# A change to a kernel

A Trainium2 kernel in raw Bass. Each change is traced through the code before it is run; then its result is given, and at the end why.

## The inputs

From the reference program:

~~~python
D_MODEL = 1024
BATCH = 1
SEQ = 512
DEPTH = 1
HEAD_DIM = 128
DN_HEADS = D_MODEL // 256
DN_WIDTH = DN_HEADS * HEAD_DIM
CONV_WIDTH = 4
CHUNK = 64
SWA_GROUPS = ((128, 1), (512, 4), (2048, 16))
N_GROUPS = 3
SWA_HEADS = D_MODEL // 256
SWA_WIDTH = SWA_HEADS * HEAD_DIM
ROPE_DIM = HEAD_DIM // 4
ROPE_THETA = 500000.0
N_BRANCHES = 2
EPS = 1e-6
NEG_INF = -1e30
IN_SIZES = (3 * DN_WIDTH, DN_WIDTH, DN_HEADS, DN_HEADS,
            N_GROUPS * SWA_WIDTH, N_GROUPS * SWA_WIDTH, N_GROUPS * SWA_WIDTH, SWA_WIDTH,
            N_BRANCHES * D_MODEL)
IN_COLS = sum(IN_SIZES)
DEPTH_2 = 2
N_MEM = 256
GRID_W = 64
Q_BLOCK = 128
NEG_INF_2 = -1e30
D_FF = 2816
MLA_HEADS = 8
MLA_Q_LORA = 256
MLA_KV_LORA = 128
MLA_NOPE = 64
MLA_ROPE = 32
MLA_QK = MLA_NOPE + MLA_ROPE
MLA_V = 64
ROPE_THETA_2 = 10000.0
SWA_HEADS_2 = 4
SWA_KV_HEADS = 2
SWA_GROUP = SWA_HEADS_2 // SWA_KV_HEADS
SWA_DH = 64
SWA_WINDOW = 128
NA_HEADS = 4
NA_DH = 64
NA_KR = 8
NA_KC = 16
MEM_HEADS = 4
def setup_inputs(seed=0):
    out = dict(first_inputs(seed))
    for name, value in second_inputs(seed + 1).items():
        if name != "x":
            out[name + "_2"] = value
    return out
def setup_inputs(seed=0):
    import zlib
    import numpy as np
    out = dict(_drawn_inputs(seed))
    spreads = {}
    factors = {'norm_w': 3.901,
     'dn_dt_bias': 8.0,
     'dn_norm_w': 5.719,
     'q_norm_w': 8.0,
     'k_norm_w': 8.0,
     'ffn1_norm_2': 4.515,
     'mla_q_norm_2': 6.844,
     'mla_kv_norm_2': 3.129,
     'mla_q_gain_2': 6.515,
     'mla_k_gain_2': 6.236,
     'swa_q_gain_2': 8.0,
     'swa_k_gain_2': 8.0,
     'swa_sink_2': 6.525,
     'na_q_gain_2': 8.0,
     'na_k_gain_2': 8.0,
     'mem_norm_x_2': 8.0,
     'mem_norm_m_2': 8.0,
     'mem_q_gain_2': 8.0,
     'mem_k_gain_2': 8.0,
     'ffn2_norm_2': 7.004}
    for name, (base, spread) in spreads.items():
        noise = np.random.default_rng([zlib.crc32(name.encode()), seed]).standard_normal(out[name].shape)
        drawn = base * np.exp(spread * noise) if base else spread * noise
        out[name] = __import__('jax').numpy.asarray(drawn.astype(out[name].dtype))
    for name, factor in factors.items():
        out[name] = (out[name] * factor).astype(out[name].dtype)
    return out
~~~

## The kernel

This version passes the check below. Parts that the changes do not touch are left out, as marked.

~~~python
from contextlib import ExitStack, contextmanager
import numpy as np
import concourse.bass as bass
from concourse import mybir
F32 = mybir.dt.float32
F32R = mybir.dt.float32r
ALU = mybir.AluOpType
ACT = mybir.ActivationFunctionType
AX = mybir.AxisListType
P = 128
T = 512
TT = T // P
D = 1024
KT = D // P
EPS = 1e-6
# ... lines 16 to 19 left out
NH = 4
CONV = 4
CHUNK = 64
WINDOWS = ((128, 1), (512, 4), (2048, 16))
NG = 3
ROPE1 = HD // 4
LAYERS = 2
NMEM = 256
# ... lines 28 to 30 left out
MLA_HEADS, NOPE, ROPE2, MLA_V = 8, 64, 32, 64
QK2 = NOPE + ROPE2
DH = 64
SWA_WINDOW = 128
NA_KR, NA_KC = 8, 16
GRP = ((0, 512), (512, 256), (768, 256))
class Tally:
    def __init__(self, credit):
        self.credit, self.count, self.turn, self.per = credit, {}, None, {}
# ... lines 40 to 45 left out
    def ready(self, s, k=1):
        self.count.setdefault((s.name, "ready"), self.credit.get(s.name, 0))
        return self._next((s.name, "ready"), k)
    def passed(self, s, value):
        self.count[(s.name, "ready")] = value
    def free(self, s, k=1):
        return self._next((s.name, "free"), k)
    @contextmanager
    def loop(self, engine, n, ready=(), free=()):
        per = {(s.name, "ready"): k for s, k in ready} | {(s.name, "free"): k for s, k in free}
        for s, _ in ready:
            self.count.setdefault((s.name, "ready"), self.credit.get(s.name, 0))
        before = {k: self.count.get(k, 0) for k in per}
        with engine.Fori(0, n) as turn:
            self.turn, self.per = turn, per
            yield turn
            self.turn, self.per = None, {}
        for k, moved in per.items():
            assert self.count.get(k, 0) - before[k] == moved, (k, self.count.get(k, 0) - before[k], moved)
            self.count[k] = before[k] + n * moved
class Scope:
    def __init__(self, nc, ctx, part, credit):
        self.nc, self.ctx, self.part, self.credit, self.sems = nc, ctx, part, credit, {}
    def sb(self, name, *shape, dtype=F32, ctx=None):
        ctx = self.ctx if ctx is None else ctx
        return ctx.enter_context(self.nc.sbuf_tensor(f"{self.part}_{name}", [P, *shape], dtype))
# ... lines 72 to 77 left out
def psum_banks(nc, ctx):
    return [ctx.enter_context(nc.psum_tensor(f"bank{i}", [P, 512], F32)) for i in range(8)]
def spread(ap, n):
    return ap.unsqueeze(2).to_broadcast([ap.shape[0], ap.shape[1], n])
class Shared:
    def __init__(self, nc, sc, banks, xT, ones, own_h=True):
        self.nc, self.banks, self.xT, self.ones = nc, banks, xT, ones
        self.ring = sc.sb("weight_ring", RING, SLOT)
        if own_h:
            self.hT = sc.sb("hT", KT, T)
        self.sq = sc.sb("squares", 2, T)
        self.rstd = sc.sb("rstd", T)
        self.w_full = [sc.sem(f"w_full{i}") for i in range(RING)]
        self.strip_done = sc.sem("strip_done", RING)
        self.squared = sc.sem("squared")
        self.sum_mm = sc.sem("sum_mm", 2)
        self.ln_done = sc.sem("ln_done")
        self.rstd_done = sc.sem("rstd_done")
        self.h_done = sc.sem("h_done")
        self.x_done = sc.sem("x_done", 2)
        self.act_done = sc.sem("act_done", 2)
        self.silu_done = sc.sem("silu_done")
def load_strip(e, seen, sh, at, src):
    slot = at % RING
    e.wait_ge(sh.strip_done, seen.free(sh.strip_done))
    width = src.shape[-1]
    e.dma_start(sh.ring[:, slot, 0:width], src).then_inc(sh.w_full[slot], 16)
    return at + 1
# ... lines 106 to 109 left out
def norm_act(e, seen, sh, src, width=T, tiles=KT, mean=D, wait_x=True, rstd=None):
# ... lines 111 to 117 left out
    e.activation(rstd[:, 0:width], sh.banks[7][:, 0:width], ACT.Ln, scale=1.0 / mean,
                 bias=EPS).then_inc(sh.ln_done, 1)
    e.wait_ge(sh.ln_done, seen.ready(sh.ln_done))
    e.activation(rstd[:, 0:width], rstd[:, 0:width], ACT.Exp, scale=-0.5).then_inc(sh.rstd_done, 1)
def norm_pe(e, seen, sh, width=T, tiles=KT):
# ... lines 123 to 126 left out
def norm_dve(e, seen, sh, src, out, gain, done, width=T, tiles=KT):
# ... lines 128 to 160 left out
class Halves:
    def __init__(self, sc, ctx_ffn):
        self.w_hi, self.w_lo = sc.sb("w_hi", 2, SLOT, dtype=F32R), sc.sb("w_lo", 2, SLOT, dtype=F32R)
        self.tmp = sc.sb("unsplit", 2, T)
        ffn = lambda name, n: sc.sb(name, n, T, dtype=F32R, ctx=ctx_ffn)
        self.h_hi, self.h_lo = ffn("h_hi", KT), ffn("h_lo", KT)
        self.a_hi, self.a_lo = ffn("act_hi", FT), ffn("act_lo", FT)
        self.w_hi_done = sc.sem("w_hi_done")
        self.w_lo_done = sc.sem("w_lo_done")
        self.h_ready = sc.sem("h_ready")
        self.h_hi_done = sc.sem("h_hi_done")
        self.a_ready = sc.sem("act_ready")
        self.a_hi_done = sc.sem("act_hi_done")
# ... lines 174 to 297 left out
class Jobs:
    def __init__(self, sc):
        self.g = sc.sb("gained", 2, T)
        self.sq = sc.sb("job_squares", 2, T)
        self.rs = sc.sb("job_rstd", 2, T)
        self.tmp = sc.sb("rope_tmp", T)
        self.squared = sc.sem("job_squared")
        self.gained = sc.sem("job_gained", 2)
        self.summed = sc.sem("job_summed", 2)
        self.lned = sc.sem("job_lned")
        self.rstd = sc.sem("job_rstd_done", 2)
        self.roped = sc.sem("job_roped")
        self.rotated = sc.sem("job_rotated")
        self.rot_read = sc.sem("job_rot_read", 1)
        self.done = sc.sem("job_done", 2)
def jobs_pe(e, seen, sh, jb, at, jobs):
    banks = sh.banks
    for j in range(len(jobs) + 1):
        if j < len(jobs):
            job = jobs[j]
# ... lines 318 to 327 left out
        if j > 0:
            job, b = jobs[j - 1], (j - 1) % 2
# ... lines 330 to 342 left out
def jobs_act(e, seen, sh, jb, jobs):
    for j in range(len(jobs) + 1):
        if j < len(jobs):
            job = jobs[j]
            r0, rn = job["rows"]
            w = job["width"]
            e.wait_ge(sh.strip_done, seen.ready(sh.strip_done, len(job["parts"])))
            e.wait_ge(jb.summed, seen.free(jb.summed))
            e.activation(jb.sq[r0:r0 + rn, j % 2, 0:w], sh.banks[j % 2][r0:r0 + rn, 0:w],
                         ACT.Square).then_inc(jb.squared, 1)
        if j > 0:
            job, b = jobs[j - 1], (j - 1) % 2
            w = job["width"]
            e.wait_ge(jb.summed, seen.ready(jb.summed))
            e.wait_ge(jb.done, seen.free(jb.done))
            e.activation(jb.rs[:, b, 0:w], sh.banks[2 + b][:, 0:w], ACT.Ln, scale=job["scale"],
                         bias=EPS).then_inc(jb.lned, 1)
            e.wait_ge(jb.lned, seen.ready(jb.lned))
            e.activation(jb.rs[:, b, 0:w], jb.rs[:, b, 0:w], ACT.Exp, scale=-0.5).then_inc(jb.rstd, 1)
def jobs_dve(e, seen, sh, jb, jobs):
    for j in range(len(jobs) + 1):
        if j < len(jobs):
            job = jobs[j]
# ... lines 366 to 368 left out
            e.wait_ge(jb.done, seen.free(jb.done))
            e.tensor_scalar(jb.g[r0:r0 + rn, j % 2, 0:w], sh.banks[j % 2][r0:r0 + rn, 0:w],
                            job["gain"][r0:r0 + rn, :], None, ALU.mult).then_inc(jb.gained, 1)
        if j > 0:
            job, b = jobs[j - 1], (j - 1) % 2
# ... lines 374 to 392 left out
            dest, dn = job["dest"]
            e.tensor_tensor(dest[0:dn, 0:w], jb.g[0:dn, b, 0:w], jb.rs[0:dn, b, 0:w],
                            ALU.mult).then_inc(jb.done, 1)
def jobs_loop(sh, jb, at, jobs):
    n = len(jobs)
    strips = sum(len(j["parts"]) for j in jobs)
    own = sum(j.get("rope") == "own" for j in jobs)
    pe_rope = sum(j.get("rope") == "pe" for j in jobs)
    slots = {}
    for i in range(strips):
        slots[(at + i) % RING] = slots.get((at + i) % RING, 0) + 16
    pe_r = [(sh.w_full[s], k) for s, k in slots.items()] + [(jb.squared, n)] + ([(jb.gained, n)] if pe_rope else [])
    pe_f = [(jb.gained, n), (jb.rstd, n)] + ([(jb.rot_read, pe_rope)] if pe_rope else [])
    act_r = [(sh.strip_done, strips), (jb.summed, n), (jb.lned, n)]
    act_f = [(jb.summed, n), (jb.done, n)]
    dve_r = [(jb.squared, n), (jb.gained, n), (jb.rstd, n)]
    if own or pe_rope:
        dve_r.append((jb.roped, 3 * own + 2 * pe_rope))
    if pe_rope:
# ... lines 412 to 426 stand in the diff
        self.maxstep = sc.sem("at_maxstep")
        self.exped = sc.sem("at_exped", 2)
        self.turned = sc.sem("at_turned")
        self.pt_done = sc.sem("at_pt_done", 2)
        self.pv_done = sc.sem("at_pv_done", 2)
        self.sunk = sc.sem("at_sunk")
        self.recip = sc.sem("at_recip")
        self.o_done = sc.sem("at_o_done", len(o_banks))
# ... lines 435 to 437 left out
def attn_pe(e, seen, sh, at_, units, ident):
# ... lines 439 to 441 left out
    def scores(u):
        for q, k, nk, bias in units[u]["segs"]:
# ... lines 444 to 446 left out
            e.matmul(banks[b][:, 0:nk], q, k, start=True, stop=True).then_inc(at_.scored, 1)
# ... lines 448 to 460 left out
    def values(u):
# ... lines 462 to 464 left out
        if unit["first"]:
            e.wait_ge(at_.o_done, seen.free(at_.o_done))
# ... lines 467 to 485 left out
def attn_act(e, seen, sh, at_, units, sink=None):
# ... lines 487 to 489 left out
    def exps(u):
        unit = units[u]
        nk = sum(s[2] for s in unit["segs"])
# ... lines 493 to 497 left out
        e.activation(at_.p[:, u % 2, 0:nk], src, ACT.Exp, bias=at_.nm[:, s:s + 1],
                     accum_out=at_.sums[:, s:s + 1]).then_inc(at_.exped, 1)
# ... lines 500 to 511 left out
    if sink is not None:
        for h, col in enumerate(sink):
            e.activation(at_.es[:, h * TT:(h + 1) * TT], at_.nm[:, h * TT:(h + 1) * TT], ACT.Exp,
                         bias=col).then_inc(at_.sunk, 1)
    copies(len(units) - 1)
def attn_dve(e, seen, sh, at_, units, finish, sink=None):
    banks = sh.banks
    seg = [0]
    def maxima(u):
        unit = units[u]
        nk = sum(s[2] for s in unit["segs"])
# ... lines 523 to 540 left out
        if sink is None:
            e.tensor_reduce(at_.nm[:, s:s + 1], src, AX.X, ALU.max, negate=True).then_inc(at_.maxed, 1)
        else:
            e.tensor_reduce(at_.mx[:, s:s + 1], src, AX.X, ALU.max).then_inc(at_.maxstep, 1)
            e.wait_ge(at_.maxstep, seen.ready(at_.maxstep))
            e.tensor_scalar(at_.nm[:, s:s + 1], at_.mx[:, s:s + 1], sink[unit["slot"] // TT], -1.0,
                            ALU.max, ALU.mult).then_inc(at_.maxed, 1)
    def store(n_units, ob, slots, out, dv):
        e.wait_ge(at_.pv_done, seen.ready(at_.pv_done, n_units))
        ns = len(slots)
# ... lines 551 to 557 stand in the diff
        e.wait_ge(at_.recip, seen.ready(at_.recip))
        for h in range(ns // TT):
            o = banks[at_.ob[ob]][:, h * TT * dv:(h + 1) * TT * dv].rearrange("p (t d) -> p t d", t=TT)
            r = spread(at_.rec[:, slots[0] + h * TT:slots[0] + (h + 1) * TT], dv)
            x = e.tensor_tensor(out(h), o, r, ALU.mult)
        x.then_inc(at_.o_done, 1)
    for u in range(len(units)):
# ... lines 565 to 570 left out
def attn_loop(at_, units, n_store, sinks=0):
    n = len(units)
    segs = sum(len(u["segs"]) for u in units)
    ch = sum(len(chunks(u)) for u in units)
    bias = units[0]["segs"][0][3] is not None
    pe_r = [(at_.exped, n), (at_.pt_done, ch)]
    pe_f = [(at_.exped, n), (at_.pt_done, ch), (at_.o_done, n_store)] + ([(at_.biased, segs)] if bias else [])
    act_r = [(at_.maxed, n), (at_.turned, ch)]
    act_f = [(at_.pv_done, n)]
    dve_r = [(at_.scored, segs), (at_.pv_done, n), (at_.recip, n_store * (2 if sinks else 1))]
    if bias:
        dve_r.append((at_.biased, segs))
    if sinks:
        dve_r += [(at_.maxstep, n), (at_.sunk, sinks)]
    dve_f = [(at_.exped, n)]
    return pe_r, pe_f, act_r, act_f, dve_r, dve_f
# ... lines 587 to 600 left out
def merged(*lists):
    out, sems = {}, {}
    for lst in lists:
        for s, k in lst:
            out[s.name] = out.get(s.name, 0) + k
            sems[s.name] = s
    return [(sems[n], k) for n, k in out.items()]
def layer_program(nc, banks, xT, const, A, layer):
    credit = {}
    with ExitStack() as ctx:
        sc = Scope(nc, ctx, "L", credit)
        c = lambda name: const[:, CONSTS[name][0]:CONSTS[name][0] + CONSTS[name][1]]
        ones, ones64, ident = c("ones"), c("ones64"), c("ident")
        sh = Shared(nc, sc, banks, xT, ones, own_h=False)
        gains = sc.sb("gains", N_GAINS)
        qg = sc.sb("scaled_q_gains", 4)
        with ExitStack() as ffn_memory:
# ... lines 618 to 625 stand in the diff
        cs2 = sc.sb("rope_cos_sin", T)
        swa_bias = sc.sb("swa_bias", 4, 3 * P)
        flat = sc.sb("area", 18 * T)
# ... lines 629 to 635 left out
        o_tok = area(TT, D)
        v_sna = area(TT, 384)
        v_mla = area(TT, 512)
# ... lines 639 to 641 left out
        m_n = area(KT, NMEM)
        v_mem = area(2, NMEM)
        o_mem = area(TT, NMEM)
# ... lines 645 to 656 left out
        o_scaled = sc.sem("o_scaled")
        m_done = sc.sem("memory_done")
        lat_rstd = jb.rs[:, 0, :]
# ... lines 660 to 715 stand in the diff
            def _(e):
                seen = Tally(credit)
                at = 0
                at = ffn_sp(e, seen, sh, at, lambda f, part: A["ffn1_in"][layer, f, part],
                            lambda n, half: A["ffn1_out"][layer, n, half])
                for i in range(4):
                    at = load_strip(e, seen, sh, at, A["w_sna_v"][layer, i])
                for i in range(3):
# ... lines 724 to 745 stand in the diff
                            lambda n, half: A["ffn2_out"][layer, n, half])
            @block.tensor
            def _(e):
                seen = Tally(credit)
                e.sem_inc(sh.strip_done, RING)
                e.sem_inc(sh.sum_mm, 2)
                e.sem_inc(jb.summed, 2)
                e.sem_inc(at_.pv_done, 2)
# ... lines 754 to 781 left out
                for k in range(3):
                    e.wait_ge(sh.squared, seen.ready(sh.squared))
                    e.matmul(banks[0 if k < 2 else 1][:, :], ones, sh.sq[:, k % 2, :], start=(k != 1),
# ... lines 785 to 787 left out
                at += 1
                for t in range(TT):
                    mm = e.matmul(banks[t][:, :], ckv[:, 0, t * P:(t + 1) * P], w[:, 0:512], start=True, stop=True)
# ... lines 791 to 811 stand in the diff
                        e.wait_ge(oT_done, seen.ready(oT_done))
                    for t in range(TT):
                        mm = e.transpose(banks[f % 2][:, t * P:(t + 1) * P], o_tok[:, t, f * P:(f + 1) * P],
                                         ident)
                    mm.then_inc(turned, 1)
                e.wait_ge(oT_done, seen.ready(oT_done, 2))
                at = resid_pe(e, seen, sh, at, sh.hT, 1, KT)
                norm_pe(e, seen, sh, NMEM)
                norm_pe(e, seen, sh)
                e.wait_ge(m_done, seen.ready(m_done, KT))
                for i in range(2):
                    w = strip_here(e, seen, sh, at)
                    at += 1
                    for k in range(KT // 2):
                        for t in range(NMEM // P):
                            mm = e.matmul(banks[t][:, 0:NMEM], m_n[:, i * 4 + k, t * P:(t + 1) * P],
                                          w[:, k * NMEM:(k + 1) * NMEM], start=(i == 0 and k == 0),
                                          stop=(i == 1 and k == 3))
# ... lines 830 to 843 stand in the diff
                    mm.then_inc(turned, 1)
                e.wait_ge(oT_done, seen.ready(oT_done, 2))
                at = resid_pe(e, seen, sh, at, o_memT, 1, 2)
# ... lines 847 to 850 left out
            def _(e):
                seen = Tally(credit)
                e.dma_start(gains[:, :], A["gains2"][layer]).then_inc(gains_in, 16)
                e.sem_inc(jb.rstd, 2)
                e.sem_inc(at_.exped, 2)
                e.sem_inc(at_.pt_done, 2)
# ... lines 857 to 866 left out
                e.dma_start(swa_bias[:, :, :], A["swa_bias"]).then_inc(small, 16)
                e.dma_start(na_bias[:, :, :, :].rearrange("p h a b -> p (h a b)"),
                            A["na_bias"][layer]).then_inc(small, 16)
                e.wait_ge(sh.strip_done, seen.ready(sh.strip_done, 4))
                for t in range(TT):
                    e.copy(v_sna[:, t, :], banks[t][:, 0:384]).then_inc(v_done, 1)
                for k in range(3):
                    e.wait_ge(sh.strip_done, seen.ready(sh.strip_done))
                    e.wait_ge(sh.sum_mm, seen.free(sh.sum_mm))
                    e.activation(sh.sq[:, k % 2, :], banks[4 + k][:, :], ACT.Square).then_inc(sh.squared, 1)
                e.wait_ge(sh.strip_done, seen.ready(sh.strip_done))
                e.activation(jb.sq[NOPE:QK2, 1, :], banks[7][NOPE:QK2, :], ACT.Square).then_inc(kr_sq, 1)
                for i, (n, bank, dst) in enumerate(((2, 0, sh.rstd), (1, 1, lat_rstd))):
                    e.wait_ge(sh.sum_mm, seen.ready(sh.sum_mm, n))
                    e.activation(dst[:, :], banks[bank][:, :], ACT.Ln, scale=1.0 / (n * P),
                                 bias=EPS).then_inc(sh.ln_done, 1)
                    e.wait_ge(sh.ln_done, seen.ready(sh.ln_done))
                    e.activation(dst[:, :], dst[:, :], ACT.Exp, scale=-0.5).then_inc(sh.rstd_done, 1)
                e.wait_ge(sh.strip_done, seen.ready(sh.strip_done))
# ... lines 886 to 903 stand in the diff
                            e.wait_ge(g_sq, i * TT + t - 1)
                        e.activation(hv.tmp[:, t % 2, 0:n], o_tok[:, t, c0:c0 + n], ACT.Square,
                                     accum_out=gsum[:, i * TT + t:i * TT + t + 1]).then_inc(g_sq, 1)
                e.wait_ge(g_sq, 3 * TT)
                e.activation(gsum[:, 0:TT], gsum[:, 0:TT], ACT.Ln, scale=1.0 / GRP[0][1], bias=EPS)\
                    .then_inc(g_sq, 1)
                e.activation(gsum[:, TT:3 * TT], gsum[:, TT:3 * TT], ACT.Ln, scale=1.0 / GRP[1][1], bias=EPS)\
                    .then_inc(g_sq, 1)
                e.wait_ge(g_sq, 3 * TT + 2)
                e.activation(gsum[:, :], gsum[:, :], ACT.Exp, scale=-0.5).then_inc(g_rstd, 1)
                for f in range(KT):
                    e.wait_ge(turned, seen.ready(turned))
                    e.mul(sh.hT[:, f, :], banks[f % 2][:, :], g("grp")[:, f:f + 1]).then_inc(oT_done, 1)
                seen.ready(sh.strip_done, KT)
                e.wait_ge(small, 64)
                norm_act(e, seen, sh, memT, NMEM, wait_x=False, rstd=lat_rstd)
                norm_act(e, seen, sh, xT)
# ... lines 921 to 930 stand in the diff
                seen.ready(sh.strip_done, KT)
                for i, w in enumerate(sh.w_full):
# ... lines 933 to 940 left out
            def _(e):
                seen = Tally(credit)
                e.sem_inc(sh.x_done, 2)
                e.sem_inc(sh.act_done, 2)
# ... lines 945 to 951 stand in the diff
                        .then_inc(scaled, 1)
                e.wait_ge(scaled, 4)
# ... lines 954 to 956 left out
                norm_dve(e, seen, sh, xT, sh.hT, g("mix"), sh.h_done)
# ... lines 958 to 972 left out
                e.wait_ge(sh.rstd_done, seen.ready(sh.rstd_done))
                e.scalar_tensor_tensor(out=ckv[:, 0, :],
# ... lines 975 to 994 stand in the diff
                        x = e.tensor_scalar(o_tok[:, t, c0:c0 + n], o_tok[:, t, c0:c0 + n],
                                            gsum[:, i * TT + t:i * TT + t + 1], None, ALU.mult)
# ... lines 997 to 999 left out
                for k in range(KT):
                    e.scalar_tensor_tensor(out=m_n[:, k, :], in0=memT[:, k, :], scalar=g("memm")[:, k:k + 1],
                                           in1=lat_rstd[:, 0:NMEM], op0=ALU.mult, op1=ALU.mult)\
# ... lines 1003 to 1014 stand in the diff
                ffn_dve(e, seen, sh, hv, ffn2_at, g("ffn2"))
                norm_dve(e, seen, sh, xT, xT, g("block"), sh.h_done)
        return list(sc.sems.values())
# ... lines 1018 to 1031 left out
def renorm_act(e, seen, sh, jb, items):
    for j in range(len(items) + 1):
        if j < len(items):
            e.wait_ge(jb.summed, seen.free(jb.summed))
            e.activation(sh.sq[:, j % 2, :], items[j]["src"], ACT.Square).then_inc(jb.squared, 1)
        if j > 0:
            b = (j - 1) % 2
            e.wait_ge(jb.summed, seen.ready(jb.summed))
            e.wait_ge(jb.done, seen.free(jb.done))
            e.activation(jb.rs[:, b, :], sh.banks[2 + b][:, :], ACT.Ln, scale=items[j - 1]["scale"],
                         bias=EPS).then_inc(jb.lned, 1)
            e.wait_ge(jb.lned, seen.ready(jb.lned))
            e.activation(jb.rs[:, b, :], jb.rs[:, b, :], ACT.Exp, scale=-0.5).then_inc(jb.rstd, 1)
# ... lines 1045 to 1050 left out
def renorm_dve(e, seen, sh, jb, items):
    for j, item in enumerate(items):
        e.wait_ge(jb.rstd, seen.ready(jb.rstd))
        e.scalar_tensor_tensor(out=item["src"], in0=item["src"], scalar=item["factor"],
                               in1=jb.rs[:, j % 2, :], op0=ALU.mult, op1=ALU.mult).then_inc(jb.done, 1)
# ... lines 1056 to 1100 left out
def block1_program(nc, banks, xT, const, A):
    credit = {}
    with ExitStack() as ctx:
        sc = Scope(nc, ctx, "B", credit)
        c = lambda name: const[:, CONSTS[name][0]:CONSTS[name][0] + CONSTS[name][1]]
        ones, ident, swap = c("ones"), c("ident"), c("swap")
        sh = Shared(nc, sc, banks, xT, ones)
        jb = Jobs(sc)
# ... lines 1109 to 1112 left out
        qg = sc.sb("scaled_q_gains", NG)
        ab = sc.sb("gate_numbers", 10, TT * NH)
        k1 = lambda name: consts1[:, CONSTS1[name][0]:CONSTS1[name][0] + CONSTS1[name][1]]
# ... lines 1116 to 1123 left out
        dn, at = place(0, 12, T)
        dn_v, dn_q, dn_k = dn[:, 0:4, :], dn[:, 4:8, :], dn[:, 8:12, :]
        aT, at = place(at, TT, 512)
        LT, at = place(at, TT, 512)
        Dm, at = place(at, TT, 512)
        DT, at = place(at, TT, 512)
        egc, at = place(at, TT, 512)
        kbe, at = place(at, TT, 512)
        kd, at = place(at, TT, 512)
        vb, at = place(at, TT, 512)
        gU, at = place(at, 2, 512)
        bI, at = place(at, 2, 512)
        vnew, state = jb.g, jb.sq
        val, at = place(4 * T, TT, NG * 512)
        qk, at = place(at, 12, T)
        big = []
# ... lines 1140 to 1142 left out
        o_tok, at = place(at, TT, 512)
        o_swaT = qk[:, 0:4, :]
        merged_, _ = place(4 * T, KT, T)
        at_ = Attn(sc, 1280, [5, 6, 7], [0, 1], [2, 3], big)
# ... lines 1147 to 1172 left out
        for hl in range(2):
            for gi in range(NG):
                for r in range(2):
                    sw_jobs.append(dict(parts=[[(k * P, sh.hT[:, k, :]) for k in range(KT)]], rows=(0, P), width=T,
                                        ones=(ones, P), scale=1.0 / HD,
                                        gain=(qg if r == 0 else g("k"))[:, gi:gi + 1], rope="pe", swap=swap,
                                        cos=k1("cos"), sin=k1("sin"),
                                        dest=(qk[:, (hl * NG + gi) * 2 + r, :], P)))
        win = k1("win").rearrange("p (g j) -> p g j", g=NG)
        def units(it):
            out = []
            for hl in range(2):
                for t in range(TT):
                    segs, vs = [], []
                    for gi in range(NG):
                        k0 = max(0, t - 1) if gi == 0 else 0
                        j = (hl * NG + gi) * 2
                        nk = (t + 1 - k0) * P
                        j0 = (k0 - t + 3) * P
                        segs.append((qk[:, j, t * P:(t + 1) * P], qk[:, j + 1, k0 * P:(t + 1) * P], nk,
                                     win[:, gi, j0:j0 + nk]))
                        vs += [val[:, kt, bass.ds((it * 2 + hl) * HD + gi * 512, HD)] for kt in range(k0, t + 1)]
                    out.append(dict(segs=segs, vs=vs, slot=hl * TT + t, dv=HD, out=(hl, t * HD),
                                    first=(t == 0)))
            return out
# ... lines 1198 to 1200 left out
        jl = lambda at: jobs_loop(sh, jb, at, sw_jobs)
        al = lambda: attn_loop(at_, units(0), 2)
# ... lines 1203 to 1209 left out
        tok = lambda t: slice(t * P, (t + 1) * P)
        hd = lambda h: slice(h * P, (h + 1) * P)
        with nc.Block() as block:
# ... lines 1213 to 1241 left out
            def _(e):
                seen = Tally(credit)
                e.sem_inc(sh.strip_done, RING)
                e.sem_inc(sh.sum_mm, 2)
                e.sem_inc(jb.summed, 2)
# ... lines 1247 to 1286 left out
                done = [0]
# ... lines 1288 to 1347 left out
                for ck in range(T // CHUNK):
# ... lines 1349 to 1364 left out
                    for h in range(NH):
                        cols = slice(h * CHUNK, (h + 1) * CHUNK)
# ... lines 1367 to 1401 left out
                with seen.loop(e, KT // 2, ready=[(s, 32) for s in sh.w_full], free=[(merged_done, 2)]):
                    for j in range(2):
                        e.wait_ge(merged_done, seen.free(merged_done))
                        for i in range(4):
                            w = strip_here(e, seen, sh, at + 4 * j + i)
                            ks = KT if i < 2 else NH
# ... lines 1408 to 1416 left out
            def _(e):
# ... lines 1418 to 1459 left out
                done = [0]
# ... lines 1461 to 1496 left out
                with seen.loop(e, NG, ready=[(sh.strip_done, 4)]) as it:
                    e.wait_ge(sh.strip_done, seen.ready(sh.strip_done, 4))
                    for t in range(TT):
                        e.copy(val[:, t, bass.ds(it * 512, 512)], banks[4 + t][:, :]).then_inc(v_done, 1)
# ... lines 1501 to 1512 left out
            def _(e):
                seen = Tally(credit)
                e.sem_inc(sh.x_done, 2)
                e.sem_inc(jb.gained, 2)
                e.sem_inc(jb.rot_read, 1)
                e.sem_inc(jb.done, 2)
                e.sem_inc(at_.biased, 3)
                e.sem_inc(at_.o_done, 2)
                e.sem_inc(conv_done, 3)
                e.sem_inc(merged_done, 2)
                e.wait_ge(loads, 5 * 16)
                e.tensor_scalar(qg[:, :], g("q"), HD ** -0.5, None, ALU.mult).then_inc(scaled, 1)
# ... lines 1525 to 1564 left out
                e.wait_ge(jb.done, 2 + 8)
                done = [0]
                def step(*name):
                    assert dve_order[done[0]] == name, (dve_order[done[0]], name)
                    if done[0]:
                        e.wait_ge(dve_s, done[0])
# ... lines 1571 to 1577 left out
                for t in range(TT):
# ... lines 1579 to 1581 left out
                    e.tensor_tensor(v3(gU[:, t % 2, :]), over(k1("upper")), per(GATE, t), ALU.mult).then_inc(dve_s, 1)
# ... lines 1583 to 1585 left out
                    e.tensor_tensor(v3(bI[:, t % 2, :]), over(ident), per(BETA, t), ALU.mult).then_inc(dve_s, 1)
                    step("mask", t)
                    e.tensor_tensor(v3(Dm[:, t, :]), over(k1("causal")), per(NGC, t), ALU.add).then_inc(dve_s, 1)
# ... lines 1589 to 1600 left out
                for t in range(TT):
# ... lines 1602 to 1607 left out
                    for what, bank_name, dst, n in (("kbe", "k_tok", kbe, BEGC), ("kd", "k_tok", kd, EGR),
# ... lines 1609 to 1611 left out
                        e.tensor_tensor(v3(dst[:, t, :]), v3(bank[:, :]), per(n, t), ALU.mult).then_inc(dve_s, 1)
# ... lines 1613 to 1667 left out
                e.wait_ge(jb.done, 2 + 8 + 4)
# ... lines 1669 to 1696 left out
        return list(sc.sems.values())
def jb_conv(jb, i):
    return (jb.g[:, 0, :], jb.g[:, 1, :], jb.rs[:, 0, :])[i]
def rows_first(w, n):
    k = w.shape[-2] // P
    lead = w.shape[:-2]
    w = w.reshape(*lead, k, P, w.shape[-1] // n, n)
    nl = len(lead)
    w = np.moveaxis(w, nl + 2, nl)
    return np.swapaxes(w, nl + 1, nl + 2).reshape(*lead, w.shape[nl], P, k * n)
def layout2(a):
    L = LAYERS
# ... lines 1709 to 1716 left out
    out["w_latent"] = rows_first(lat, P)
    swapped = np.concatenate([kr[..., 16:], kr[..., :16]], -1)
    out["w_krope"] = rows_first(np.concatenate([kr, swapped], -1), 64)[:, 0]
    swa, na = m[..., 416:928], m[..., 928:]
    sq, skk, sv = swa[..., :256], swa[..., 256:384], swa[..., 384:]
    nq, nk, nv = na[..., :256], na[..., 256:512], na[..., 512:]
# ... lines 1723 to 1729 stand in the diff
    ukv = a["mla_w_ukv_2"].reshape(L, P, MLA_HEADS, 128)
    out["w_mla_k"] = np.moveaxis(ukv[..., :64], 2, 1)
    out["w_mla_v"] = ukv[..., 64:].reshape(L, P, 512)
    out["w_mix_out"] = rows_first(a["w_mix_out_2"], P)
# ... lines 1734 to 1740 stand in the diff
    two = lambda x: np.concatenate([x, x], -1)[..., None]
    mla_gain = lambda x: np.concatenate([x, x[:, 80:96], x[:, 64:80]], -1)[..., None]
    out["gains2"] = np.concatenate([
# ... lines 1744 to 1760 left out
def layout1(a):
    w = a["w_in"][0]
    o = np.cumsum([0, 1536, 512, 4, 4, 1536, 1536, 1536, 512, 2048])
    qkv, z, b, al, sq, sk, sv, sz, gates = (w[:, o[i]:o[i + 1]] for i in range(9))
# ... lines 1765 to 1822 left out
def program(nc, A, out):
    with ExitStack() as ctx:
        banks = psum_banks(nc, ctx)
        xT = ctx.enter_context(nc.sbuf_tensor("residual", [P, KT, T], F32))
# ... lines 1827 to 1844 left out
    A = {n: nc.dram_tensor(n, v.shape, mybir.dt.from_np(v.dtype), kind="ExternalInput").ap()
         for n, v in arrays.items()}
# ... lines 1847 to 1850 left out
~~~

## The check

Each version is built for the chip and then run in the instruction-level simulator with its race detector on. The run must end, and the outputs must be finite and agree with the reference within bounds. A version can fail by a data race, a semaphore race, a deadlock, NaN or inf, wrong values, a read of memory that it has not written, or a refusal by the build. The simulator fills memory that was never written with NaN and refuses most reads of bytes that still belong to an earlier tile.

## Change 1, to the kernel above

~~~diff
--- before.py
+++ after.py
@@ -412,15 +412,15 @@
         dve_r += [(jb.rotated, pe_rope), (jb.rot_read, pe_rope)]
     return pe_r, pe_f, act_r, act_f, dve_r, [(jb.done, n)], strips
 class Attn:
-    def __init__(self, sc, keys, s_banks, t_banks, o_banks, big):
+    def __init__(self, sc, keys, s_banks, t_banks, o_banks, big, slots=8):
         self.sb_, self.tb, self.ob = s_banks, t_banks, o_banks
         self.keys = keys
         self.sc, self.p, self.pt = big
-        self.nm = sc.sb("neg_max", 8)
-        self.mx = sc.sb("row_max", 8)
-        self.sums = sc.sb("row_sums", 8)
-        self.es = sc.sb("sink_exp", 8)
-        self.rec = sc.sb("row_recip", 8)
+        self.nm = sc.sb("neg_max", slots)
+        self.mx = sc.sb("row_max", slots)
+        self.sums = sc.sb("row_sums", slots)
+        self.es = sc.sb("sink_exp", slots)
+        self.rec = sc.sb("row_recip", slots)
         self.scored = sc.sem("at_scored")
         self.biased = sc.sem("at_biased", len(s_banks))
         self.maxed = sc.sem("at_maxed")
@@ -551,7 +551,7 @@
         sums = at_.sums[:, slots[0]:slots[-1] + 1]
         rec = at_.rec[:, slots[0]:slots[-1] + 1]
         if sink is not None:
-            e.wait_ge(at_.sunk, seen.ready(at_.sunk, len(sink)))
+            e.wait_ge(at_.sunk, seen.ready(at_.sunk, ns // TT))
             e.tensor_tensor(sums, sums, at_.es[:, slots[0]:slots[-1] + 1], ALU.add).then_inc(at_.recip, 1)
             e.wait_ge(at_.recip, seen.ready(at_.recip))
         e.reciprocal(rec, sums).then_inc(at_.recip, 1)
@@ -618,8 +618,9 @@
             hv = Halves(sc, ffn_memory)
         sh.hT = sc.sb("hT", KT, T)
         jb = Jobs(sc)
-        at_ = Attn(sc, T, [4, 5], [2, 6], [7], [sc.sb(n, 2, T) for n in ("scores", "probs", "probsT")])
-        qk = sc.sb("qk", 4, T)
+        at_ = Attn(sc, T, [4, 5], [2, 3], [6, 7], [sc.sb(n, 2, T) for n in ("scores", "probs", "probsT")],
+                   4 * TT)
+        qk = sc.sb("qk", 8, T)
         memT = sc.sb("memT", KT, NMEM)
         na_bias = sc.sb("na_bias", NH, 14, GRID_W)
         gsum = sc.sb("group_sums", 12)
@@ -660,56 +661,59 @@
         def k_parts(n_strips, ks, cols, src, width=T):
             return [[(i * cols, src[:, s * ks + i, 0:width]) for i in range(ks)] for s in range(n_strips)]
         mla_jobs = []
-        for h in range(2):
+        for h in range(4):
             mla_jobs.append(dict(parts=[[(0, cq[:, 0, :]), (P, cq[:, 1, :])]], rows=(0, P), width=T,
                                  ones=(ones, QK2), scale=1.0 / QK2, gain=qg[:, 0:1], rope="own", cos_sin=cs2,
                                  dest=(qk[:, 2 * h, :], QK2)))
             mla_jobs.append(dict(parts=[[(0, ckv[:, 0, :])]],
                                  rows=(0, NOPE), width=T, ones=(ones, QK2), scale=1.0 / QK2, gain=g("mlak"),
                                  dest=(qk[:, 2 * h + 1, :], QK2)))
-        def pair_jobs(q, k, n_strips, ks, src_q, src_k, wk):
+        def pair_jobs(tile, q, k, n_strips, ks, src_q, src_k, wk):
             return [dict(parts=k_parts(n_strips, ks, P, src_q), rows=(0, P), width=T, ones=(ones64, P),
-                         scale=1.0 / DH, gain=q, dest=(qk[:, 0, :], P)),
+                         scale=1.0 / DH, gain=q, dest=(qk[:, tile, :], P)),
                     dict(parts=k_parts(n_strips, ks, P, src_k, wk), rows=(0, P), width=wk, ones=(ones64, P),
-                         scale=1.0 / DH, gain=k, dest=(qk[:, 1, :], P))]
-        swa_jobs = pair_jobs(qg[:, 1:2], g("swak"), 1, KT, sh.hT, sh.hT, T)
-        na_jobs = pair_jobs(qg[:, 2:3], g("nak"), 1, KT, sh.hT, sh.hT, T)
-        mem_jobs = pair_jobs(qg[:, 3:4], g("memk"), 2, KT // 2, sh.hT, m_n, NMEM)
-        def units(kind, it):
+                         scale=1.0 / DH, gain=k, dest=(qk[:, tile + 1, :], P))]
+        sna_jobs = [job for i in range(4) for job in pair_jobs(
+            2 * i, qg[:, 1 + i // 2:2 + i // 2], g("swak" if i < 2 else "nak"), 1, KT, sh.hT, sh.hT, T)]
+        mem_jobs = [job for i in range(2) for job in pair_jobs(
+            2 * i, qg[:, 3:4], g("memk"), 2, KT // 2, sh.hT, m_n, NMEM)]
+        def units(kind, it=0):
             out = []
-            for h in range(2):
+            for h in range(4):
                 for t in range(TT):
                     tok = slice(t * P, (t + 1) * P)
                     k0, k1, bias = 0, TT, None
                     if kind == "mla":
                         q, k = qk[0:QK2, 2 * h, tok], qk[0:QK2, 2 * h + 1, :]
-                        v = lambda kt, h=h: v_mla[:, kt, bass.ds((it * 2 + h) * MLA_V, MLA_V)]
+                        v = lambda kt, h=h: v_mla[:, kt, bass.ds((it * 4 + h) * MLA_V, MLA_V)]
                     else:
-                        r = slice(h * DH, (h + 1) * DH)
-                        q, k = qk[r, 0, tok], qk[r, 1, :]
+                        r = slice(h % 2 * DH, (h % 2 + 1) * DH)
+                        tile = 2 * (h // 2) + (4 if kind == "na" else 0)
+                        q, k = qk[r, tile, tok], qk[r, tile + 1, :]
                     if kind == "swa":
                         k0, k1 = max(0, t - 1), min(TT, t + 2)
-                        v = lambda kt: v_sna[:, kt, bass.ds(it * DH, DH)]
+                        v = lambda kt, h=h: v_sna[:, kt, h // 2 * DH:(h // 2 + 1) * DH]
                         base = (k0 - (t - 1)) * P
-                        bias = swa_bias[:, it * 2 + h, base:base + (k1 - k0) * P]
+                        bias = swa_bias[:, h, base:base + (k1 - k0) * P]
                     if kind == "na":
-                        v = lambda kt, h=h: v_sna[:, kt, bass.ds((it * 2 + h) * DH + P, DH)]
-                        bias = na_bias[:, it * 2 + h, 6 - 2 * t:14 - 2 * t, :].rearrange("p a b -> p (a b)")
+                        v = lambda kt, h=h: v_sna[:, kt, h * DH + P:(h + 1) * DH + P]
+                        bias = na_bias[:, h, 6 - 2 * t:14 - 2 * t, :].rearrange("p a b -> p (a b)")
                     if kind == "mem":
                         k1 = NMEM // P
-                        v = lambda kt, h=h: v_mem[:, kt, bass.ds((it * 2 + h) * DH, DH)]
+                        v = lambda kt, h=h: v_mem[:, kt, h * DH:(h + 1) * DH]
                     out.append(dict(segs=[(q, k[:, k0 * P:k1 * P], (k1 - k0) * P, bias)],
                                     vs=[v(kt) for kt in range(k0, k1)], slot=h * TT + t, dv=DH,
-                                    out=(0, (h * TT + t) * DH), first=(h == 0 and t == 0)))
+                                    out=(h // 2, (h % 2 * TT + t) * DH), first=(h % 2 == 0 and t == 0)))
             return out
-        def store(it, dst, col0):
+        def store(dst, col0, early=True):
             n = 2 * TT
-            return {n: (n, 0, list(range(n)), lambda h: dst[:, :, bass.ds((it * 2 + h) * DH + col0, DH)], DH)}
-        def sinks(it):
-            return [g("sink")[:, bass.ds(it * 2 + h, 1)] for h in range(2)]
+            cols = lambda i: dst[:, :, bass.ds(col0 + i * DH, DH)]
+            return {(n + 2 if early else 2 * n): (n, 0, list(range(n)), lambda h: cols(h), DH),
+                    2 * n + 1: (n, 1, list(range(n, 2 * n)), lambda h: cols(2 + h), DH)}
+        sinks = [g("sink")[:, h:h + 1] for h in range(4)]
         mla_c = lambda at: jobs_loop(sh, jb, at, mla_jobs)
         def at_loop(kind, n_sinks=0):
-            return attn_loop(at_, units(kind, 0), 1, n_sinks)
+            return attn_loop(at_, units(kind), 2, n_sinks)
         ffn2_at = (2 * FT + 2 * KT) + 4 + 5 + 2 * MLA_HEADS + 8 + KT + (2 + 8 + KT)
         with nc.Block() as block:
             @block.sync
@@ -724,22 +728,18 @@
                     at = load_strip(e, seen, sh, at, A["w_latent"][layer, i])
                 at = load_strip(e, seen, sh, at, A["w_krope"][layer])
                 at = load_strip(e, seen, sh, at, A["w_mla_v"][layer])
-                with seen.loop(e, MLA_HEADS // 2, free=[(sh.strip_done, 4)]) as it:
-                    for h in range(2):
-                        load_strip(e, seen, sh, at + 2 * h, A["w_mla_q"][layer, it * 2 + h])
-                        load_strip(e, seen, sh, at + 2 * h + 1, A["w_mla_k"][layer, it * 2 + h])
+                with seen.loop(e, MLA_HEADS // 4, free=[(sh.strip_done, 8)]) as it:
+                    for h in range(4):
+                        load_strip(e, seen, sh, at + 2 * h, A["w_mla_q"][layer, it * 4 + h])
+                        load_strip(e, seen, sh, at + 2 * h + 1, A["w_mla_k"][layer, it * 4 + h])
                 at += 2 * MLA_HEADS
-                with seen.loop(e, 2, free=[(sh.strip_done, 4)]) as it:
-                    for i in range(4):
-                        load_strip(e, seen, sh, at + i, A["w_sna_qk"][layer, it, i])
-                at += 8
+                for i in range(8):
+                    at = load_strip(e, seen, sh, at, A["w_sna_qk"][layer, i])
                 at = resid_sp(e, seen, sh, at, lambda n, part: A["w_mix_out"][layer, n], 1)
                 for i in range(2):
                     at = load_strip(e, seen, sh, at, A["w_mem_v"][layer, i])
-                with seen.loop(e, 2, free=[(sh.strip_done, 4)]) as it:
-                    for i in range(4):
-                        load_strip(e, seen, sh, at + i, A["w_mem_qk"][layer, it, i])
-                at += 8
+                for i in range(8):
+                    at = load_strip(e, seen, sh, at, A["w_mem_qk"][layer, i])
                 at = resid_sp(e, seen, sh, at, lambda n, part: A["w_mem_o"][layer, n], 1)
                 assert at == ffn2_at
                 at = ffn_sp(e, seen, sh, at, lambda f, part: A["ffn2_in"][layer, f, part],
@@ -791,21 +791,16 @@
                 mm.then_inc(sh.strip_done, 1)
                 e.wait_ge(v_done, seen.ready(v_done, TT))
                 jl, al = mla_c(at), at_loop("mla")
-                with seen.loop(e, MLA_HEADS // 2, ready=merged(jl[0], al[0], [(jb.done, 4)]),
+                with seen.loop(e, MLA_HEADS // 4, ready=merged(jl[0], al[0], [(jb.done, 8)]),
                                free=merged(jl[1], al[1])) as it:
                     jobs_pe(e, seen, sh, jb, at, mla_jobs)
-                    e.wait_ge(jb.done, seen.ready(jb.done, 4))
+                    e.wait_ge(jb.done, seen.ready(jb.done, 8))
                     attn_pe(e, seen, sh, at_, units("mla", it), ident)
                 at += 2 * MLA_HEADS
-                j1, j2 = jobs_loop(sh, jb, at, swa_jobs), jobs_loop(sh, jb, at + 2, na_jobs)
-                a1, a2 = at_loop("swa", 2), at_loop("na")
-                with seen.loop(e, 2, ready=merged(j1[0], j2[0], a1[0], a2[0], [(jb.done, 4)]),
-                               free=merged(j1[1], j2[1], a1[1], a2[1])) as it:
-                    for kind, jobs, off in (("swa", swa_jobs, 0), ("na", na_jobs, 2)):
-                        jobs_pe(e, seen, sh, jb, at + off, jobs)
-                        e.wait_ge(jb.done, seen.ready(jb.done, 2))
-                        attn_pe(e, seen, sh, at_, units(kind, it), ident)
-                at += 8
+                at = jobs_pe(e, seen, sh, jb, at, sna_jobs)
+                e.wait_ge(jb.done, seen.ready(jb.done, 8))
+                attn_pe(e, seen, sh, at_, units("swa"), ident)
+                attn_pe(e, seen, sh, at_, units("na"), ident)
                 e.wait_ge(o_scaled, seen.ready(o_scaled, TT))
                 for f in range(KT):
                     if f >= 2:
@@ -830,14 +825,10 @@
                     mm.then_inc(sh.strip_done, 1)
                 e.wait_ge(v_done, seen.ready(v_done, 2))
                 e.wait_ge(sh.h_done, seen.ready(sh.h_done, KT))
-                jl, al = jobs_loop(sh, jb, at, mem_jobs), at_loop("mem")
-                with seen.loop(e, 2, ready=merged(jl[0], al[0], [(jb.done, 2)]),
-                               free=merged(jl[1], al[1])) as it:
-                    jobs_pe(e, seen, sh, jb, at, mem_jobs)
-                    e.wait_ge(jb.done, seen.ready(jb.done, 2))
-                    attn_pe(e, seen, sh, at_, units("mem", it), ident)
-                at += 8
-                e.wait_ge(at_.o_done, 1 + 4 + 4 + 2)
+                at = jobs_pe(e, seen, sh, jb, at, mem_jobs)
+                e.wait_ge(jb.done, seen.ready(jb.done, 4))
+                attn_pe(e, seen, sh, at_, units("mem"), ident)
+                e.wait_ge(at_.o_done, 2 + 2 * 5)
                 for f in range(2):
                     for t in range(TT):
                         mm = e.transpose(banks[f][:, t * P:(t + 1) * P], o_mem[:, t, f * P:(f + 1) * P], ident)
@@ -886,18 +877,13 @@
                 for t in range(TT):
                     e.copy(v_mla[:, t, :], banks[t][:, :]).then_inc(v_done, 1)
                 jl, al = mla_c(0), at_loop("mla")
-                with seen.loop(e, MLA_HEADS // 2, ready=merged(jl[2], al[2]), free=merged(jl[3], al[3])) as it:
+                with seen.loop(e, MLA_HEADS // 4, ready=merged(jl[2], al[2]), free=merged(jl[3], al[3])) as it:
                     jobs_act(e, seen, sh, jb, mla_jobs)
                     attn_act(e, seen, sh, at_, units("mla", it))
-                j1, j2 = jobs_loop(sh, jb, 0, swa_jobs), jobs_loop(sh, jb, 0, na_jobs)
-                a1, a2 = at_loop("swa", 2), at_loop("na")
-                with seen.loop(e, 2, ready=merged(j1[2], j2[2], a1[2], a2[2]),
-                               free=merged(j1[3], j2[3], a1[3], a2[3])) as it:
-                    jobs_act(e, seen, sh, jb, swa_jobs)
-                    attn_act(e, seen, sh, at_, units("swa", it), sinks(it))
-                    jobs_act(e, seen, sh, jb, na_jobs)
-                    attn_act(e, seen, sh, at_, units("na", it))
-                e.wait_ge(at_.o_done, 1 + 4 + 4)
+                jobs_act(e, seen, sh, jb, sna_jobs)
+                attn_act(e, seen, sh, at_, units("swa"), sinks)
+                attn_act(e, seen, sh, at_, units("na"))
+                e.wait_ge(at_.o_done, 2 + 2 * 4)
                 for i, (c0, n) in enumerate(GRP):
                     for t in range(TT):
                         if i * TT + t >= 2:
@@ -921,10 +907,8 @@
                 e.wait_ge(sh.strip_done, seen.ready(sh.strip_done, 2))
                 for t in range(2):
                     e.copy(v_mem[:, t, :], banks[t][:, 0:NMEM]).then_inc(v_done, 1)
-                jl, al = jobs_loop(sh, jb, 0, mem_jobs), at_loop("mem")
-                with seen.loop(e, 2, ready=merged(jl[2], al[2]), free=merged(jl[3], al[3])) as it:
-                    jobs_act(e, seen, sh, jb, mem_jobs)
-                    attn_act(e, seen, sh, at_, units("mem", it))
+                jobs_act(e, seen, sh, jb, mem_jobs)
+                attn_act(e, seen, sh, at_, units("mem"))
                 for f in range(2):
                     e.wait_ge(turned, seen.ready(turned))
                     e.copy(o_memT[:, f, :], banks[f][:, :]).then_inc(oT_done, 1)
@@ -945,7 +929,7 @@
                 e.sem_inc(jb.gained, 2)
                 e.sem_inc(jb.done, 2)
                 e.sem_inc(at_.biased, 2)
-                e.sem_inc(at_.o_done, 1)
+                e.sem_inc(at_.o_done, 2)
                 e.wait_ge(gains_in, 16)
                 for i, (name, n) in enumerate((("mlaq", QK2), ("swaq", DH), ("naq", DH), ("memq", DH))):
                     e.tensor_scalar(qg[:, i:i + 1], g(name), float(n) ** -0.5, None, ALU.mult)\
@@ -975,20 +959,15 @@
                                        in0=banks[6][:, :], scalar=g("ckv"), in1=lat_rstd[:, :],
                                        op0=ALU.mult, op1=ALU.mult).then_inc(lat_done, 1)
                 jl, al = mla_c(0), at_loop("mla")
-                with seen.loop(e, MLA_HEADS // 2, ready=merged(jl[4], al[4], [(sh.strip_done, 4)]),
+                with seen.loop(e, MLA_HEADS // 4, ready=merged(jl[4], al[4], [(sh.strip_done, 8)]),
                                free=merged(jl[5], al[5])) as it:
                     jobs_dve(e, seen, sh, jb, mla_jobs)
-                    seen.ready(sh.strip_done, 4)
-                    attn_dve(e, seen, sh, at_, units("mla", it), store(it, o_tok, 0))
-                j1, j2 = jobs_loop(sh, jb, 0, swa_jobs), jobs_loop(sh, jb, 0, na_jobs)
-                a1, a2 = at_loop("swa", 2), at_loop("na")
-                with seen.loop(e, 2, ready=merged(j1[4], j2[4], a1[4], a2[4], [(sh.strip_done, 4)]),
-                               free=merged(j1[5], j2[5], a1[5], a2[5])) as it:
-                    seen.ready(sh.strip_done, 4)
-                    jobs_dve(e, seen, sh, jb, swa_jobs)
-                    attn_dve(e, seen, sh, at_, units("swa", it), store(it, o_tok, 512), sinks(it))
-                    jobs_dve(e, seen, sh, jb, na_jobs)
-                    attn_dve(e, seen, sh, at_, units("na", it), store(it, o_tok, 768))
+                    seen.ready(sh.strip_done, 8)
+                    attn_dve(e, seen, sh, at_, units("mla", it), store(o_tok, it * (4 * DH)))
+                seen.ready(sh.strip_done, 8)
+                jobs_dve(e, seen, sh, jb, sna_jobs)
+                attn_dve(e, seen, sh, at_, units("swa"), store(o_tok, GRP[1][0], False), sinks)
+                attn_dve(e, seen, sh, at_, units("na"), store(o_tok, GRP[2][0]))
                 e.wait_ge(g_rstd, 1)
                 for t in range(TT):
                     for i, (c0, n) in enumerate(GRP):
@@ -1003,12 +982,9 @@
                         .then_inc(m_done, 1)
                 norm_dve(e, seen, sh, xT, sh.hT, g("memx"), sh.h_done)
                 seen.ready(sh.strip_done, 2)
-                jl, al = jobs_loop(sh, jb, 0, mem_jobs), at_loop("mem")
-                with seen.loop(e, 2, ready=merged(jl[4], al[4], [(sh.strip_done, 4)]),
-                               free=merged(jl[5], al[5])) as it:
-                    jobs_dve(e, seen, sh, jb, mem_jobs)
-                    seen.ready(sh.strip_done, 4)
-                    attn_dve(e, seen, sh, at_, units("mem", it), store(it, o_mem, 0))
+                seen.ready(sh.strip_done, 8)
+                jobs_dve(e, seen, sh, jb, mem_jobs)
+                attn_dve(e, seen, sh, at_, units("mem"), store(o_mem, 0))
                 resid_dve(e, seen, sh, 1, 1.0)
                 for i in range(2):
                     split_strip_dve(e, seen, sh, hv, ffn2_at + i, W_IN)
@@ -1723,7 +1699,8 @@
     v = np.concatenate([sv, nv], -1)
     out["w_sna_v"] = np.swapaxes(v.reshape(L, 4, 2, P, 384), 2, 3).reshape(L, 4, P, 768)
     kk = np.concatenate([skk[..., :64], skk[..., :64], skk[..., 64:], skk[..., 64:]], -1)
-    out["w_sna_qk"] = np.stack([rows_first(w, P) for w in (sq, kk, nq, nk)], 2)
+    out["w_sna_qk"] = np.concatenate([np.stack([rows_first(q, P), rows_first(k, P)], 2).reshape(L, 4, P, -1)
+                                      for q, k in ((sq, kk), (nq, nk))], 1)
     uq = a["mla_w_uq_2"].reshape(L, 256, MLA_HEADS, QK2)
     uq = np.concatenate([uq, uq[..., 80:96], uq[..., 64:80]], -1)
     out["w_mla_q"] = rows_first(uq.reshape(L, 256, MLA_HEADS * P), P)
@@ -1734,7 +1711,7 @@
     wq = rows_first(a["mem_w_q_2"], P).reshape(L, 2, P, 2, 512)
     kv = a["mem_w_kv_2"]
     wk = rows_first(kv[..., :256], P).reshape(L, 2, P, 2, 512)
-    out["w_mem_qk"] = np.concatenate([np.moveaxis(wq, 3, 2), np.moveaxis(wk, 3, 2)], 2)
+    out["w_mem_qk"] = np.concatenate([np.moveaxis(wq, 3, 2), np.moveaxis(wk, 3, 2)], 2).reshape(L, 8, P, 512)
     out["w_mem_v"] = np.swapaxes(kv[..., 256:].reshape(L, 2, 4, P, 256), 2, 3).reshape(L, 2, P, 1024)
     out["w_mem_o"] = rows_first(a["mem_w_o_2"], P)
     col = lambda x: np.swapaxes(x.reshape(L, -1, P), 1, 2)
~~~

### Trace

1. Hunks in order.
 - `Attn`: `slots` sizes `nm`, `mx`, `sums`, `es`, `rec`.
 - `store` in `attn_dve`: the `sunk` wait becomes `ns // TT`.
 - Layer allocation: score banks [4,5] stay, transpose banks [2,6] become [2,3], output banks [7] become [6,7], slots 16, `qk` 4 to 8 tiles.
 - Jobs, `units`, `store`, `sinks`: four heads per call, 16 units, two stores, new tile indices.
 - sync: MLA loop of 2 turns with 8 strips; the SWA/NA and memory strips are unrolled.
 - tensor, scalar, vector: loops changed to match; `o_done` constants 12 and 10, credit 2.
 - `layout2`: `w_sna_qk` reordered, `w_mem_qk` reshaped.

2. `Attn` slots. `slot=h * TT + t` reaches 3*4+3 = 15, and 4 * TT = 16 columns exist. Block 1 keeps the default 8, with slots hl*4+t up to 7. `es[:, h * TT:(h + 1) * TT]` for h = 3 is 12:16. In range.

3. `sunk`. Does the first store see the right sums? The scalar engine issues four `es` activations, each adding 1. Store 0 has ns = 8 and waits 2, covering heads 0 and 1, which are slots 0 to 7. Store 1 waits for 4 in total. The Trainium skill states that ScalarE's queue is strict FIFO, so the k-th increment belongs to head k-1. `recip` counts two per store as before. Closed.

4. Why `early=False` for SWA: sinks are issued after all exponentials, so a store at u = 10 would wait for `sunk` ahead of the maxima the scalar engine still needs. Keys are 16 and 17, both past the 16 units. The tail of `attn_dve` that consumes keys is left out; the old key 8 with 8 units shows that a key equal to the unit count is served, but whether 17 is served is not printed.

5. Early store at u = 10: can it block a unit that it needs? It waits for `pv_done` of units 0 to 7. Value 7 needs its exponential and copy, and at most a few later scores through the pipelining. By u = 10 the vector engine has issued maxima at least through 9. The second group's first value (unit 8) asks `o_done` >= 2, which the two credits give. No cycle is visible in the printed lines.

6. Output banks. `out=(h // 2, (h % 2 * TT + t) * DH)` gives offsets 0 to 448, ending at column 512, one bank. `first` is true for h = 0 and 2 at t = 0. The n-th first waits for `o_done` >= n; with 2 credits that is n-2 stores finished. For the third group that is store 1, the last reader of bank 6; for the fourth, store 2 on bank 7. An early store reads bank 6 while the tensor engine writes bank 7, so no collision. Totals: MLA 2 turns * 2 = 4, SWA 2, NA 2, giving 2 + 8 = 10 for `2 + 2 * 4`; memory brings 12 for `2 + 2 * 5`. Both agree.

7. Banks 2 and 3 now serve both transposes and the jobs' sums (`sh.banks[2 + b]`). Can a transpose overwrite a sum still being read? The tensor engine waits `seen.ready(jb.done, 8)` (4 for memory) before `attn_pe`; `done` follows `rstd`, which follows the Ln read. The reverse: the next turn's sums could meet a copy still reading bank 3. `pe_r` carries `(at_.pt_done, ch)`, so the tensor engine has consumed every copy's increment before the turn ends. Closed both ways.

8. Bank 6 formerly held the latent for `ckv`. Its reader signals `lat_done`, and the tensor engine's value matmuls use `ckv` before the attention, then wait `v_done`. Bank 7 held sums of norms before; memory attention comes after `h_done`, after the Ln. After the mixing attention, `o_scaled` follows all stores, so `norm_pe` on bank 7 is safe.

9. `qk` and job parity. MLA dests are 2h and 2h+1, up to 7. Key jobs remain at odd j, so buffer slot 1, where `jb.sq[NOPE:QK2, 1, :]` was left, is never used by a query job. The next turn's `qk` writes follow both stores, which waited for all 16 `pv_done`, hence after all scores. SNA tiles: i = 0..3 gives 0, 2, 4, 6; gains `qg[:, 1:2]` twice, then `2:3` twice. Units read SWA 2*(h//2) = 0, 0, 2, 2 and NA 4, 4, 6, 6, rows h%2*64. Memory uses 0 and 2. All match.

10. Loop counts. MLA: 8 jobs, 8 strips, 16 units; `o_done` 2, `recip` 2, `jb.done` 8. Block 1's `(s, 32)` over 8 strips implies four ring slots, and 8 is a multiple of 4, so a fixed `at` is right on both turns. Strips: 16, 8, KT, 2, 8, KT agree with `ffn2_at`. Memory jobs have two parts each, 4 * 2 = 8 strips, matching `seen.ready(sh.strip_done, 8)`.

11. `at = jobs_pe(...)` needs a returned index; the function's last lines are left out, and printed earlier calls ignored it. No finding can rest on that.

12. Weights. Stacking q and k on axis 2 gives (L,2,2,P,1024), reshaped to q0,k0,q1,k1; SWA precedes NA. `kk` duplicates each key head in a strip, so strip h//2 serves heads 2i and 2i+1. SWA values take `h // 2 * DH`, NA values h*64+128. `w_mem_qk` (L,2,4,P,512) flattens to q,q,k,k per tile, the order `mem_jobs` consumes. Stores write 512 + i*64 and 768 + i*64, and `it * 256` for MLA. Correct.

13. SWA to NA without jobs between. Is `nm` or `sums` overwritten early? Both SWA stores, with all four `sunk` and the `recip` waits, precede NA's first maximum on the vector engine, and NA's exponentials wait for `maxed`. Score banks are guarded by `biased`, transposed probabilities by `pv_done`, both cumulative; 16 segments keep the two-buffer parity. Closed.

14. Space. `qk` grows by 8192 bytes and the slots by 160. The visible attention-side tiles come to about 127,300 bytes and the persistent ones about 71,700 plus constants, roughly 201,000 against about 213,000 usable by the Trainium skill. It fits with over 5 KiB to spare. The tiles overlaying FFN memory shift, and `na_bias` now straddles both activation halves; the wait before its load is left out, though it is issued after the FFN on that queue.

15. Forecast: no fault follows from the printed lines. The riskiest new access is the transposes in banks 2 and 3, closed by the `jb.done` wait and the `pt_done` waits. What remains are the unseen key handling in `attn_dve` and the return of `jobs_pe`. The version is expected to pass.

Verdict before the run: it passes the check (chance of passing: 84 in 100).

### Result

The version passed the check.

## Why change 1 passed

A near version deadlocked:

~~~text
DeadlockException: Deadlock detected!
simulate(): machine quiescent with 16 timeline(s) still parked — deadlock:
  Core 0: PE waits for DVE, DVE waits for PE.
  The program has branches, so an instruction said to be still to come may never run.
  Core 0: PE is stuck at I-5737 (Matmult, kernel.py:469): L_at_o_done (Sem193) is 5 and must be >= 6. DVE I-7854 (EventSemaphore, just before kernel.py:935) adds 1 on each pass of its loop, and DVE is stuck in that loop at I-8407; 8 more instructions would add to it.
[cut]
~~~

From that version to this one:

~~~diff
--- before.py
+++ after.py
@@ -930,5 +930,5 @@
                 e.sem_inc(jb.done, 2)
                 e.sem_inc(at_.biased, 2)
-                e.sem_inc(at_.o_done, 1)
+                e.sem_inc(at_.o_done, 2)
                 e.wait_ge(gains_in, 16)
                 for i, (name, n) in enumerate((("mlaq", QK2), ("swaq", DH), ("naq", DH), ("memq", DH))):
~~~

The easiest place to break is the pairing of a late store with two output banks. `store(o_tok, GRP[1][0], False)` gives the first SWA store key 2n = 16, after the units 0 to 15. Yet SWA's second head pair starts at unit 8, and in `values` its `first` unit makes PE run `e.wait_ge(at_.o_done, seen.free(at_.o_done))`.

The n-th such wait asks for n. MLA makes four (two turns of two) and SWA's second pair makes the sixth. In this version `e.sem_inc(at_.o_done, 2)` plus four MLA stores gives 6, so PE goes on into bank 7 while bank 6 still awaits its store. For each bank the next group then waits for the store that read it.

The near version granted 1. Its message reports `L_at_o_done` "is 5 and must be >= 6", and 1 + 4 = 5. Likely PE stood at SWA's second pair: the missing increment is the first SWA store, which DVE issues only after maxima whose scores PE, halted, had not issued. The message itself names the PE–DVE cycle; the unit is inferred. The rule comes from the code: with two output banks, here `[6, 7]`, the opening credit must equal their number when a store comes after scores that PE issues only past the next group's first wait. MLA's early stores, at u = 10, did not need the second credit: the count of 5 shows that all four MLA stores, early and late, were made with one.

On a chip. No chip run of this version is shown, and a pass in the simulator leaves that open.

The trace in hindsight. The forecast was right. Step 6 decided it: with two credits the n-th group waits for n-2 finished stores, so the sixth needs only MLA's four. Step 4 supplied the reason that the SWA stores are late. The trace did not join the two by running the sixth wait. Step 5 tested only the early store at u = 10.



Steps 4 and 5 rested on left-out lines of `attn_dve` and `attn_pe`; step 7 on the unseen `pt_done` waits, step 11 on the unseen return of `jobs_pe`, step 14 on unprinted sizes and the left-out wait before the `na_bias` load. The pass settles for the simulator that keys 16 and 17 are served, that `jobs_pe` returns a usable index and that the tiles fit.

To carry over. When an attention helper gains a second output bank and some stores are deferred until after all units, check that the opening credit of the output semaphore equals the bank count, by running the first wait that precedes a deferred store.
